# A change to a kernel

A Trainium2 kernel in raw Bass. Each change is traced through the code before it is run; then its result is given, and at the end why.

## The inputs

From the reference program:

~~~python
D_MODEL = 1024
BATCH = 1
SEQ = 512
DEPTH = 1
D_A = D_MODEL
K_A = 3
D_B = D_MODEL
K_B = 31
N_MEM = 256
N_HEADS = 4
HEAD_DIM = D_MODEL // N_HEADS
D_ATT = N_HEADS * HEAD_DIM
N_BRANCH = 3
D_FF = 2816
K_F = 3
EPS = 1e-6
IN_SPLITS = (3 * D_A, 3 * D_A + 2 * D_B, 3 * D_A + 2 * D_B + D_ATT)
D_IN = 3 * D_A + 2 * D_B + D_ATT + N_BRANCH * D_MODEL
N_MIXERS = 4
NEG = -1e30
BIG = 1e30
T5_BUCKETS = 32
T5_MAX_DIST = 128
ATTN_HEADS = 16
HEAD_DIM_2 = D_MODEL // ATTN_HEADS
KV_HEADS = 4
GQA = ATTN_HEADS // KV_HEADS
Q_BLOCK = 128
SWA_WINDOW = 128
RWKV_HEAD = 64
RWKV_HEADS = D_MODEL // RWKV_HEAD
RWKV_LORA_W = 64
RWKV_LORA_A = 64
RWKV_GN_EPS = 64e-5
NSA_CMP_LEN = 32
NSA_CMP_STRIDE = 16
NSA_CMP_HIDDEN = 128
NSA_SEL_LEN = 64
NSA_TOPK = 16
NSA_WINDOW = 512
NSA_SEL_QCHUNK = 64
LRU_WIDTH = 1280
LRU_BLOCKS = 16
LRU_BLOCK = LRU_WIDTH // LRU_BLOCKS
LRU_C = 8.0
CONV_WIDTH = 4
_drawn_inputs = setup_inputs
def setup_inputs(seed=0):
    out = dict(first_inputs(seed))
    for name, value in second_inputs(seed + 1).items():
        if name != "x":
            out[name + "_2"] = value
    return out
def setup_inputs(seed=0):
    import zlib
    import numpy as np
    out = dict(_drawn_inputs(seed))
    spreads = {}
    factors = {'norm_mix_g': 2.859,
     'norm_mem_g': 8.0,
     'b_gate': 8.0,
     'conv_b_bias': 4.177,
     'ln_b_g': 7.733,
     'ln_b_b': 8.0,
     'norm_ffn_g': 4.333,
     'norm_final_g': 2.913,
     'norm_g_2': 5.023,
     'a_sinks_2': 33.825}
    for name, (base, spread) in spreads.items():
        noise = np.random.default_rng([zlib.crc32(name.encode()), seed]).standard_normal(out[name].shape)
        drawn = base * np.exp(spread * noise) if base else spread * noise
        out[name] = __import__('jax').numpy.asarray(drawn.astype(out[name].dtype))
    for name, factor in factors.items():
        out[name] = (out[name] * factor).astype(out[name].dtype)
    return out
~~~

## The kernel

This version passes the check below. Parts that the changes do not touch are left out, as marked.

~~~python
from contextlib import ExitStack
import concourse.bass as bass
from concourse import mybir
F32 = mybir.dt.float32
F32R = mybir.dt.float32r
ALU = mybir.AluOpType
ACT = mybir.ActivationFunctionType
AX_X = mybir.AxisListType.X
P = 128
SEQ = 512
D = 1024
KT = D // P
MEM = 256
TAPS = 31
F_TILES = 22
HEADS_A, HEADS_B, KV_B = 4, 16, 4
WINDOW = 128
EPS = 1e-6
NEG = -1e30
UNIT = KT * P
SLOTS = 4
R_KV = 0
R_LONG = 4
R_Q = 8
R_SHORT = 10
R_MIX_A = 16
R_MIX_C = 20
R_MIX_B = 24
R_OUT = 28
R_UP = 30
R_DOWN = 41
R_QKV = 47
R_Z = 50
R_LAST = 52
ROUNDS = 54
DOWN_SKIPS = 4
LAST_BY_TILE = 5
CHUNKS = 4
CHUNK = UNIT // CHUNKS
CONV_LONG = (5, 4)
CONV_Q = 4
CONV_SHORT = (6, 0, 2, 6, 0, 3)
CONV_A = (6, 5)
CONV_ENDS = 3
LN_MEAN = 4
LN_CENTRE = {5: (0, 1), 6: (2, 3), 7: (4, 5), 8: (6, 7)}
LN_TOTAL = 9
LN_ROOT = 10
LN_TILES = {11: (0, 1), 12: (2, 3), 13: (4, 5), 14: (6, 7)}
Z_BANK = 3
PARAMS = {}
_at = 0
for _name, _n in (("g_mix", KT), ("g_mem", KT), ("long_w", KT * TAPS), ("long_b", KT), ("ln_g", KT), ("ln_b", KT),
                  ("gate_b", 3 * KT), ("short_w", 3 * KT), ("g_ffn", KT), ("ffn_w", 3 * 2 * F_TILES),
                  ("g_final", KT), ("g_second", KT), ("g_last", KT), ("sinks", HEADS_B)):
    PARAMS[_name] = _at
    _at += _n
N_PARAMS = _at
N_MEM, N_X, N_LN, N_FFN, N_FINAL, N_LAST = range(-2, 4)
def build(nc, weights, x, mem, params, consts, table, onehot, rows_g, out):
    with ExitStack() as ctx:
        base = 16512
        top = [0]
        def sb(name, shape, dt, kb=None):
            n = 4
            for v in shape[1:]:
                n *= v
            if kb is None:
                at = TEMPS + top[0]
                top[0] += (n + 31) // 32 * 32
            else:
                at = int(kb * 1024)
            return nc.alloc_sbuf_tensor_at(name, shape, dt, offset=base + at)
        TEMPS = 185 * 1024
        def sem(name):
            return ctx.enter_context(nc.semaphore(name))
        raw = [sb(f"w_raw{s}", [P, UNIT], F32, 4 * s) for s in range(SLOTS)]
        w_high = sb("w_high", [P, SLOTS, UNIT], F32R, 16)
        w_low = sb("w_low", [P, SLOTS, UNIT], F32R, 32)
        h_high = sb("h_high", [P, KT, SEQ], F32R, 48)
        h_low = sb("h_low", [P, KT, SEQ], F32R, 64)
        long_u = sb("long_u", [P, KT, SEQ + 1], F32, 80)
        x_in = sb("x_in", [P, KT, SEQ], F32, 97)
        q_high = sb("q_high", [P, KT, SEQ], F32R, 97)
# ... lines 85 to 104 left out
        x_sq = sb("x_sq", [P, KT, SEQ], F32, 64)
# ... lines 106 to 132 left out
        par = sb("par", [P, N_PARAMS], F32)
# ... lines 134 to 162 left out
        x_sum = part[:, 0, :]
# ... lines 164 to 167 left out
        def col(name, j):
            return par[:, bass.ds(j + PARAMS[name], 1)]
        acc = ctx.enter_context(nc.psum_tensor("acc", [P, SLOTS, SEQ], F32))
        side = ctx.enter_context(nc.psum_tensor("side", [P, 4, SEQ], F32))
        strip_dram = nc.dram_tensor("strip_dram", [HEADS_B, 3 * P], F32, kind="Internal")
        rows_dram = nc.dram_tensor("rows_dram", [P, HEADS_B * 3 * P], F32, kind="Internal")
        landed = [sem(f"weights_landed{s}") for s in range(SLOTS)]
        first_landed = [sem(f"first_landed{c}") for c in range(CHUNKS)]
        chunk_high = sem("chunk_high")
        chunk_low = sem("chunk_low")
        weight_high = sem("weight_high")
        weight_low = sem("weight_low")
# ... lines 180 to 182 left out
        x_again = sem("x_again")
        mem_landed = [sem(f"mem_landed{i}") for i in range(CHUNKS)]
        mem_squared = sem("mem_squared")
        mem_added = sem("mem_added")
        x_squared = sem("x_squared")
        x_added = sem("x_added")
        par_landed = sem("par_landed")
        consts_landed = sem("consts_landed")
        pads_set = sem("pads_set")
        zeros_set = sem("zeros_set")
        squared = sem("squared")
        square_added = sem("square_added")
        sum_cleared = sem("sum_cleared")
# ... lines 196 to 288 left out
        def uses(m, s):
            if not isinstance(m, int) or m < R_QKV:
                return m
            if m < R_LAST:
                return m - DOWN_SKIPS
            return R_Z - DOWN_SKIPS + m - R_LAST + (KT if s == Z_BANK else 0)
        def stats(norm, n):
            return (slice(4, 4 + n), 2) if norm == N_MEM else (slice(0, n), 3)
        def at_least(eng, s, n):
            if not isinstance(n, int) or n > 0:
                eng.wait_ge(s, n)
        def older(step):
            return sum(1 for t in range(step) if t % 8 >= 2)
        SILU_TILES = {2 * KT - 4: (0, 1, 2, 3, 4, 5), 2 * KT - 1: (6,)}
        GATE_TILES = {2 * KT - 2: (0, 1), 2 * KT - 1: (2, 3)}
        def take_window(act, it):
            p, n = it // 4, it % 4
            act.wait_ge(sw_pv, it + 1)
            act.activation(o2[:, 4 * p:4 * p + 4, n * P:(n + 1) * P],
                           acc[:, 2, :].rearrange("p (r c) -> p r c", r=4), ACT.Copy).then_inc(sw_out, 1)
        block = ctx.enter_context(nc.Block())
        @block.sync
        def _(sp):
            for c in range(CHUNKS):
                at = c * CHUNK
                for s in range(2):
                    sp.dma_start(raw[s][:, at:at + CHUNK], weights[s, :, at:at + CHUNK]).then_inc(first_landed[c], 16)
            for s in range(2, SLOTS):
                sp.dma_start(raw[s][:, :], weights[s]).then_inc(landed[s], 16)
            def load(m, s):
                sp.wait_ge(weight_low, 4 * m + (s - 3))
                sp.dma_start(raw[s][:, :], weights[4 * m + s]).then_inc(landed[s], 16)
            def load_x(i):
                sp.dma_start(x_in[:, 2 * i:2 * i + 2, :], x[:, 2 * i:2 * i + 2, :]).then_inc(x_landed[i], 16)
            load_x(0)
            load_x(1)
            load(1, 0)
            load(1, 1)
            load_x(2)
            load(1, 2)
            load(1, 3)
            load_x(3)
            with sp.Fori(2, ROUNDS) as m:
                for s in range(SLOTS):
                    load(m, s)
            for t in range(4):
                sp.wait_ge(result_ready, t + 1)
                sp.dma_start(out[t * P:(t + 1) * P, 0:SEQ], result[:, t, 0:SEQ]).then_inc(stored, 16)
            sp.wait_ge(stored, 16 * 8)
        @block.gpsimd
        def _(pool):
            pool.memset(conv_sum, 0.0).then_inc(zeros_set, 1)
            pool.dma_start(ones, consts[:, 0:P]).then_inc(consts_landed, 16)
            pool.dma_start(ident, consts[:, P:2 * P]).then_inc(consts_landed, 16)
            pool.memset(long_u[:, :, 0:1], 0.0).then_inc(pads_set, 1)
            for k in range(1, KT):
                pool.wait_ge(x_squared, k + 1)
                at_least(pool, x_added, k - 1)
                pool.tensor_tensor(x_sum, x_sum if k > 1 else x_sq[:, 0, :], x_sq[:, k, :], ALU.add)\
                    .then_inc(x_added, 1)
            pool.wait_ge(ln_low, KT)
            pool.dma_start(x1[:, :, :], x).then_inc(x_again, 16)
            pool.wait_ge(ffn_low, F_TILES)
            pool.dma_start(table_sb, table).then_inc(tables_landed, 16)
            pool.dma_start(onehot_sb, onehot[0:32, :]).then_inc(tables_landed, 16)
            pool.dma_start(neg_sb, onehot[32:48, :]).then_inc(tables_landed, 16)
            pool.wait_ge(strip_ready, 1)
            pool.dma_start(strip_dram[:, :], strip).then_inc(strip_stored, 16)
            pool.wait_ge(strip_stored, 16)
            row = HEADS_B * 3 * P
            pool.dma_start(rows_dram[:, :], bass.AP(strip_dram, 0, [[0, P], [1, row]])).then_inc(strip_stored, 16)
            pool.wait_ge(strip_stored, 32)
            toeplitz = bass.AP(rows_dram, P - 1, [[row - 1, P], [3 * P, HEADS_B], [1, 2 * P]])
            pool.wait_ge(unit_done, 4 * R_QKV)
            pool.dma_start(g_final_rows[:, :], bass.AP(rows_g.tensor, 0, [[0, P], [1, D]])).then_inc(rows_landed, 16)
            pool.dma_start(bias[:, :, :], toeplitz).then_inc(bias_landed, 16)
            pool.wait_ge(bias_landed, 16)
            pool.wait_ge(sw_step, 6 * 2 * KT)
            pool.dma_start(g_last_rows[:, :], bass.AP(rows_g.tensor, D, [[0, P], [1, D]])).then_inc(rows_landed, 16)
            pool.wait_ge(rows_landed, 32)
        @block.scalar
        def _(act):
            def round_high(m, s):
                if isinstance(m, int) and m >= ROUNDS:
                    return
                act.wait_ge(landed[s], 16 * m + (16 if s >= 2 else 0))
                at_least(act, unit_done, 4 * m + (s - 3))
                act.activation(w_high[:, s, :], raw[s][:, :], ACT.Copy).then_inc(weight_high, 1)
            def ahead(m, s):
                round_high(m + (s + 2) // 4, (s + 2) % 4)
            def squares(norm, k, src, width, *waits):
                n = KT * norm + k
                for w in waits:
                    act.wait_ge(*w)
                at_least(act, square_added, n - 1)
                act.activation(square[:, k % 2, 0:width], src, ACT.Square).then_inc(squared, 1)
            def root(norm, n=SEQ // P):
                cols, _ = stats(norm, n)
                act.wait_ge(recip_done, norm + 3)
                act.activation(root_col[:, cols], stat_col[:, cols], ACT.Sqrt).then_inc(root_done, 1)
            def high_tiles(first, high, width):
                for k in range(KT):
                    act.wait_ge(scaled, first - KT + k + 1)
                    act.activation(high[:, k, :], part[:, k % 2, 0:width], ACT.Copy).then_inc(act_high, 1)
            def gate_of(m, half, bias_col=None):
                act.wait_ge(unit_done, 4 * m + (2 * half + 1))
                at_least(act, taken[2 * half + 1], m)
                act.activation(gate[:, half, :], acc[:, 2 * half, :], ACT.Sigmoid,
                               bias=0.0 if bias_col is None else bias_col).then_inc(taken[2 * half], 1)
            def x_high(k):
                act.wait_ge(scaled, k + 1)
                act.activation(h_high[:, k, :], part[:, k % 2, :], ACT.Copy).then_inc(act_high, 1)
            def load_memory(c):
                act.dma_start(mem_in[:, 2 * c:2 * c + 2, :], mem[:, 2 * c:2 * c + 2, :]).then_inc(mem_landed[c], 16)
            load_memory(0)
            act.dma_start(par[:, :], params).then_inc(par_landed, 16)
            for c in range(1, CHUNKS):
                load_memory(c)
            for c in range(CHUNKS):
                act.wait_ge(first_landed[c], 32)
                for s in range(2):
                    at = c * CHUNK
                    act.activation(w_high[:, s, at:at + CHUNK], raw[s][:, at:at + CHUNK], ACT.Copy)\
                       .then_inc(chunk_high if c < CHUNKS - 1 else weight_high, 1)
                if c == 0:
                    act.wait_ge(par_landed, 16)
                act.wait_ge(mem_landed[c], 16)
                for k in range(2 * c, 2 * c + 2):
                    act.activation(mem_high[:, k, :], mem_in[:, k, :], ACT.Copy, scale=col("g_mem", k))\
                       .then_inc(act_high, 1)
            def unit_high(*units):
                for i in units:
                    round_high(i // 4, i % 4)
            def mem_squares(c):
                act.activation(mem_sq[:, c, :].rearrange("p (a b) -> p a b", a=2), mem_in[:, 2 * c:2 * c + 2, :],
                               ACT.Square).then_inc(mem_squared, 1)
            def x_squares(i):
                act.wait_ge(x_landed[i], 16)
                for k in (2 * i, 2 * i + 1):
                    act.activation(x_sq[:, k, :], x_in[:, k, :], ACT.Square).then_inc(x_squared, 1)
            def take_values(v):
                act.wait_ge(unit_done, 2 * SLOTS + 2 * v + 2)
                for t in range(2):
                    src = side[:, v, 2 * P * t:2 * P * (t + 1)] if v < 2 else acc[:, 2 * (v - 2) + t, 0:2 * P]
                    act.activation(v_mem[:, t, 2 * P * v:2 * P * (v + 1)], src, ACT.Copy,
                                   scale=root_col[:, 4 + t:5 + t]).then_inc(taken[2 * (v % 2) + t], 1)
            unit_high(2)
            mem_squares(0)
            mem_squares(1)
            unit_high(3)
            mem_squares(2)
            mem_squares(3)
            x_squares(0)
            unit_high(4, 5)
            x_squares(1)
            unit_high(6)
            x_squares(2)
            unit_high(7)
            x_squares(3)
            unit_high(8)
            root(N_MEM, MEM // P)
            unit_high(9, 10, 11)
            root(N_X)
            for k in range(2):
                x_high(k)
            take_values(0)
            unit_high(12, 13)
            for k in range(2, 5):
                x_high(k)
            take_values(1)
            unit_high(14, 15)
            for k in range(5, KT):
                x_high(k)
            take_values(2)
            unit_high(16, 17)
            take_values(3)
            for s in range(SLOTS):
                act.wait_ge(taken[s], 2)
            with act.Fori(R_LONG, R_Q) as m:
                for s in range(SLOTS):
                    ahead(m, s)
                    if s % 2 == 1:
                        gate_of(m, s // 2)
# ... lines 472 to 519 left out
            def mix_round(m, first, branch, extra=None):
                for s in range(SLOTS):
                    ahead(m, s)
                    if s % 2 == 1:
                        gate_of(m, s // 2, col("gate_b", 2 * m + (s // 2 - 2 * first + KT * branch)))
                    if extra:
                        extra(m, s)
            def merge_high(m, s):
                if s % 2 == 1:
                    j = 2 * m + (s // 2 - 2 * R_MIX_B)
                    act.wait_ge(merge_done, j + (KT + 1))
                    act.activation(m_high[:, j, :], merged[:, j, :], ACT.Copy).then_inc(merged_high, 1)
            with act.Fori(R_MIX_A, R_MIX_C) as m:
                mix_round(m, R_MIX_A, 0)
            def ln_work(m, s):
# ... lines 535 to 540 left out
                for k in LN_TILES.get(i, ()):
                    act.wait_ge(ln_scaled, k + 1)
                    act.activation(part[:, k % 2, :], part[:, k % 2, :], ACT.Silu, bias=col("ln_b", k),
                                   scale=col("ln_g", k)).then_inc(ln_silu, 1)
                    act.wait_ge(ln_silu, k + 1)
                    act.activation(yb_high[:, k, :], part[:, k % 2, :], ACT.Copy).then_inc(ln_high, 1)
# ... lines 547 to 550 left out
            def residual_round(m, first, norm, src, gained=False):
                for s in range(SLOTS):
                    ahead(m, s)
                    n = 4 * m + (s - 4 * first)
                    act.wait_ge(taken[s], uses(first, s) + 1 + (m - first))
                    at_least(act, square_added, n + (KT * norm - 1))
                    act.activation(square[:, s % 2, :], src[:, n, :], ACT.Square).then_inc(squared, 1)
                    if gained:
                        act.activation(xg_high[:, n, :], src[:, n, :], ACT.Copy, scale=col("g_ffn", n))\
                           .then_inc(gained_high, 1)
# ... lines 561 to 621 left out
            def exps(step):
                lo = 0 if step % 8 >= 2 else P
                pr, sm = sw_probs[step % 3], sw_small[step % 3]
                act.wait_ge(sw_minus, step + 1)
                act.wait_ge(sw_step, 6 * step + 6)
                for r in range(4):
                    act.activation(pr[:, r, lo:], pr[:, r, lo:], ACT.Exp, bias=sm[:, 0, r:r + 1],
                                   accum_out=sm[:, 1, r:r + 1]).then_inc(sw_exp, 1)
                act.activation(sm[:, 2, :], sm[:, 2, :], ACT.Exp).then_inc(sw_exp, 1)
            def gate_high(k):
                act.wait_ge(gated, k + 1)
                act.activation(o2_high[:, k, :], part[:, k % 2, :], ACT.Copy).then_inc(gated_high, 1)
            def silus(tiles):
                for k in tiles:
                    act.wait_ge(taken[Z_BANK], uses(R_Z, 0) + k + 1)
                    act.activation(z[:, k, :], z[:, k, :], ACT.Silu).then_inc(z_silu, 1)
# ... lines 638 to 689 left out
        def _(pe):
            def product(m, s, moving, width=SEQ, blocks=range(KT), bank=None, first=True, last=True,
                        used=None, ready=None, skip=0, ends=True):
                bank = s if bank is None else bank
                pe.wait_ge(weight_low, 4 * m + (s + 1))
                if first:
                    at_least(pe, taken[bank], uses(m, bank) if used is None else used)
# ... lines 697 to 705 left out
            def two(m, s, moving, ready, width=SEQ, between={}):
                for i in range(2):
                    pe.wait_ge(weight_low, 4 * m + (s + i + 1))
                    at_least(pe, taken[s + i], uses(m, s + i))
                for k in range(KT):
# ... lines 711 to 713 left out
                    for i in range(2):
# ... lines 715 to 718 left out
                        if k == KT - 1:
                            mm.then_inc(unit_done, 1)
            def rows(m, s, still, tiles, of=None):
                pe.wait_ge(weight_low, 4 * m + (s + 2))
                for i in range(2):
                    at_least(pe, taken[s + i], uses(m, s + i))
# ... lines 725 to 734 left out
            def total(norm, width):
                if norm == N_MEM:
                    pe.wait_ge(mem_added, CHUNKS)
                elif norm == N_X:
                    pe.wait_ge(x_added, KT - 1)
                else:
                    pe.wait_ge(square_added, KT * (norm + 1))
                bank = stats(norm, 1)[1]
                sums = x_sum if norm == N_X else sum_sq
                for t in range(width // P):
                    mm = pe.matmul(side[:, bank, t:t + 1], sums[:, t * P:(t + 1) * P], ones[:, 0:1],
                                   start=True, stop=True)
                mm.then_inc(stat_done, 1)
            def spread(norm, width):
                pe.wait_ge(root_done, norm + 3)
                cols, bank = stats(norm, width // P)
                for t in range(width // P):
                    mm = pe.matmul(side[:, bank, t * P:(t + 1) * P], root_col[:, cols][:, t:t + 1].broadcast_to((P, P)), ident,
                                   start=True, stop=True)
                mm.then_inc(rstd_ready, 1)
            h = (h_high, h_low)
            memory = (mem_high, mem_low)
            def key_part(i, k):
                s, at = i % 4, MEM * (i // 4)
                for w, v in ((w_high, 0), (w_high, 1), (w_low, 0)):
                    mm = pe.matmul(acc[:, s, at:at + MEM], w[:, s, k * P:(k + 1) * P], memory[v][:, k, :],
                                   start=k == 0 and w is w_high and v == 0, stop=k == KT - 1 and w is w_low)
                if k == KT - 1:
                    mm.then_inc(unit_done, 1)
            def key_unit(i):
                pe.wait_ge(weight_low, i + 1)
                for k in range(KT):
                    key_part(i, k)
            def value_rows(v, t):
                m, s = R_KV + 2 + v // 2, 2 * (v % 2)
                pe.wait_ge(weight_low, 4 * m + s + 2)
                if v >= 2:
                    pe.wait_ge(taken[s + t], m)
                dst = side[:, v, 2 * P * t:2 * P * (t + 1)] if v < 2 else acc[:, s + t, 0:2 * P]
                for k in range(KT):
                    for o, w in ((mem_high, w_high), (mem_high, w_low), (mem_low, w_high)):
                        mm = pe.matmul(dst, o[:, k, t * P:(t + 1) * P], w[:, s:s + 2, k * P:(k + 1) * P],
                                       start=k == 0 and o is mem_high and w is w_high,
                                       stop=k == KT - 1 and o is mem_low)
                if t == 1:
                    mm.then_inc(unit_done, 2)
            pe.wait_ge(zeros_set, 1)
            for width in (SEQ, SEQ, SEQ, MEM):
                pe.matmul(side[:, 3, 0:width], conv_sum[:, 0:P], conv_sum[:, 0:width], start=True, stop=True)
            for k in range(KT):
                c = k // 2
                if k % 2 == 0 and c < CHUNKS - 1:
                    pe.wait_ge(chunk_low, 2 * c + 2)
                if k == 2 * CHUNKS - 2:
                    pe.wait_ge(weight_low, 2)
                pe.wait_ge(act_low, k + 1)
                for i in range(2):
                    key_part(i, k)
            for i in range(2, 6):
                key_unit(i)
            pe.wait_ge(consts_landed, 32)
            total(N_MEM, MEM)
            key_unit(6)
            spread(N_MEM, MEM)
            key_unit(7)
            total(N_X, SEQ)
            value_rows(0, 0)
            spread(N_X, SEQ)
            value_rows(0, 1)
            for v in range(1, 4):
                for t in range(2):
                    value_rows(v, t)
            two(R_LONG, 0, h, (act_low, KT))
# ... lines 808 to 854 left out
            def mix_round(m, moving):
                for s in range(SLOTS):
                    product(m, s, h if s % 2 == 0 else moving)
# ... lines 858 to 888 left out
            def down_body(i):
                for e in range(12):
                    m, s = 3 * i + (R_DOWN + e // 4), e % 4
                    blocks = (range(0, 8), range(8, 15), range(15, 22))[e % 3]
                    if e < 3:
                        pe.wait_ge(ffn_low, blocks[-1] + 1)
                    product(m, s, (f_high, f_low), blocks=blocks, bank=e // 3, first=e % 3 == 0,
                            last=e % 3 == 2, used=i + R_DOWN)
# ... lines 897 to 915 left out
            def turn_x(n):
                t, half = n // 2, n % 2
                at_least(pe, y_ready, n - 1)
                for c in range(4):
                    mm = pe.transpose(side[:, n % 2, c * P:(c + 1) * P], x2[:, 4 * half + c, t * P:(t + 1) * P], ident)
                mm.then_inc(y_turned, 1)
# ... lines 922 to 932 left out
            def window_of(step):
                n = step % 8 // 2
                return step // 8, step % 2, n, (0, 1) if n else (1,)
            def scores(step):
                p, half, n, blocks = window_of(step)
                at_least(pe, sw_step, 6 * (step - 2) + 4)
                for i in range(2):
                    for e in range(2):
                        at = 64 * e
                        mm = pe.matmul(side[:, 2 * (step % 2) + e, MEM * i + P * blocks[0]:MEM * i + MEM],
                                       q2[at:at + 64, 4 * p + 2 * half + i, n * P:(n + 1) * P],
                                       k2[at:at + 64, p, (n - 1 + blocks[0]) * P:(n + 1) * P], start=True, stop=True)
                mm.then_inc(sw_scores, 1)
            def turn(step):
                blocks = window_of(step)[3]
                pe.wait_ge(sw_ready, step + 1)
                at_least(pe, sw_own_turned, step)
                at_least(pe, sw_older_turned, older(step))
                for b in blocks:
                    for r in range(4):
                        mm = pe.transpose(acc[:, b, r * P:(r + 1) * P], sw_probs[step % 3][:, r, b * P:(b + 1) * P],
                                          ident)
                mm.then_inc(sw_turned, 1)
# ... lines 956 to 989 left out
            def last(k, t, half):
                s, bank = k % 4, (acc if t < 2 else side)[:, 2 * (t % 2) + half, :]
                for o, w in ((o2_high, w_high), (o2_high, w_low), (o2_low, w_high)):
                    mm = pe.matmul(bank, o[:, k, t * P:(t + 1) * P], w[:, s, half * SEQ:(half + 1) * SEQ],
                                   start=k == 0 and o is o2_high and w is w_high, stop=k == KT - 1 and o is o2_low)
                return mm
            pe.wait_ge(sw_step, 6 * 2 * KT)
            for k in range(LAST_BY_TILE):
                pe.wait_ge(weight_low, 4 * R_LAST + k + 1)
                pe.wait_ge(gated_low, k + 1)
                for t in (2, 3, 0, 1):
# ... lines 1001 to 1008 left out
                mm.then_inc(unit_done, 1)
            pe.wait_ge(weight_low, 4 * R_LAST + KT)
            pe.wait_ge(gated_low, KT)
            for t in range(4):
# ... lines 1013 to 1017 left out
        def _(dve):
            def take_low(m, s):
                if isinstance(m, int) and m >= ROUNDS:
                    return
                dve.wait_ge(weight_high, 4 * m + (s + 1))
                dve.tensor_tensor(w_low[:, s, :], raw[s][:, :], w_high[:, s, :].bitcast(F32), ALU.subtract)\
                   .then_inc(weight_low, 1)
            def ahead(m, s):
                take_low(m + (s + 2) // 4, (s + 2) % 4)
            def clear_sum(n):
                dve.memset(sum_sq[:, :], 0.0).then_inc(sum_cleared, 1)
            def add_square(norm, k, slot, width=SEQ):
                n = k + KT * norm
                dve.wait_ge(squared, n + 1)
                at_least(dve, square_added, n)
                dve.wait_ge(sum_cleared, norm + 1)
                dve.tensor_tensor(sum_sq[:, 0:width], sum_sq[:, 0:width], square[:, slot, 0:width], ALU.add)\
                   .then_inc(square_added, 1)
            def mean_square(norm, width):
                n = width // P
                cols, bank = stats(norm, n)
                dve.wait_ge(stat_done, norm + 3)
                dve.tensor_scalar(stat_col[:, cols], side[:, bank, 0:n], 1.0 / D, EPS, ALU.mult, ALU.add)\
                   .then_inc(stat_read, 1)
                dve.wait_ge(stat_read, norm + 3)
                dve.reciprocal(stat_col[:, cols], stat_col[:, cols]).then_inc(recip_done, 1)
                if norm >= N_LN:
                    clear_sum(norm + 1)
            def scale_tile(first, k, src, gain, width):
                dve.scalar_tensor_tensor(part[:, k % 2, 0:width], src, col(gain, k), side[:, 3, 0:width],
                                         ALU.mult, ALU.mult).then_inc(scaled, 1)
            def low_tile(first, k, high, low, width):
                dve.wait_ge(act_high, first + k + 1)
                dve.tensor_tensor(low[:, k, :], part[:, k % 2, 0:width], high[:, k, :].bitcast(F32), ALU.subtract)\
                   .then_inc(act_low, 1)
            def scale_all(norm, first, src, gain, high, low, width):
                dve.wait_ge(rstd_ready, norm + 3)
                for k in range(KT):
                    at_least(dve, act_low, first + k - 1)
                    scale_tile(first, k, src[:, k, :], gain, width)
                    if k:
                        low_tile(first, k - 1, high, low, width)
                low_tile(first, KT - 1, high, low, width)
            taps = list(range(1, TAPS)) + [0]
            def conv(tile, ops):
                for n in ops:
# ... lines 1064 to 1069 left out
                    w = col("long_w", TAPS * tile + (TAPS - 1 - shift))
                    if n == 0:
                        dve.wait_ge(taken[1 + 2 * (tile % 2)], R_LONG + tile // 2 + 1)
                        at_least(dve, conv_step, 32 * tile)
                        dve.tensor_scalar(conv_acc, long_u[:, tile, 0:SEQ], w, col("long_b", tile),
                                          ALU.mult, ALU.add).then_inc(conv_step, 1)
                    elif shift:
                        dve.wait_ge(conv_step, 32 * tile + n)
                        dve.scalar_tensor_tensor(conv_acc[:, shift:SEQ], long_u[:, tile, 1:SEQ + 1 - shift], w,
                                                 conv_acc[:, shift:SEQ], ALU.mult, ALU.add).then_inc(conv_step, 1)
                    else:
                        dve.wait_ge(conv_step, 32 * tile + n)
                        dve.scalar_tensor_tensor(long_u[:, tile, 1:SEQ + 1], long_u[:, tile, 1:SEQ + 1], w,
                                                 conv_acc, ALU.mult, ALU.add).then_inc(conv_step, 1)
            for c in range(CHUNKS):
                for s in range(2):
                    at = c * CHUNK
                    if c < CHUNKS - 1:
                        dve.wait_ge(chunk_high, 2 * c + s + 1)
                    else:
                        dve.wait_ge(weight_high, s + 1)
                    dve.tensor_tensor(w_low[:, s, at:at + CHUNK], raw[s][:, at:at + CHUNK],
                                      w_high[:, s, at:at + CHUNK].bitcast(F32), ALU.subtract)\
                       .then_inc(chunk_low if c < CHUNKS - 1 else weight_low, 1)
                dve.wait_ge(par_landed, 16)
                for k in range(2 * c, 2 * c + 2):
                    dve.wait_ge(act_high, k + 1)
                    dve.scalar_tensor_tensor(mem_low[:, k, :], mem_in[:, k, :], col("g_mem", k),
                                             mem_high[:, k, :].bitcast(F32), ALU.mult, ALU.subtract)\
                       .then_inc(act_low, 1)
            def unit_low(*units):
                for i in units:
                    take_low(i // 4, i % 4)
            def add_mem_squares(c):
                dve.wait_ge(mem_squared, c + 1)
                at_least(dve, mem_added, c - 1)
                dve.tensor_tensor(sum_sq[:, :], sum_sq[:, :] if c > 1 else mem_sq[:, 0, :], mem_sq[:, c, :], ALU.add)\
                   .then_inc(mem_added, 1)
            def take_k(*tiles):
                for k in tiles:
                    dve.wait_ge(unit_done, 4 + k % 4 + 1)
                    dve.tensor_tensor(k_mem[:, k, :], acc[:, k % 4, MEM * (k // 4):MEM * (k // 4 + 1)], rstd_mem,
                                      ALU.mult).then_inc(taken[k % 4], 1)
            def x_tiles(*tiles):
                for k in tiles:
                    if k > 1:
                        dve.wait_ge(act_low, KT + k - 1)
                    scale_tile(KT, k, x_in[:, k, :], "g_mix", SEQ)
                    if k:
                        low_tile(KT, k - 1, h_high, h_low, SEQ)
            unit_low(2)
            add_mem_squares(1)
            unit_low(3)
            add_mem_squares(2)
            add_mem_squares(3)
            dve.wait_ge(mem_added, CHUNKS - 1)
            dve.tensor_tensor(sum_sq[:, 0:MEM], sum_sq[:, 0:MEM], sum_sq[:, MEM:2 * MEM], ALU.add)\
               .then_inc(mem_added, 1)
            unit_low(4, 5, 6, 7, 8)
            mean_square(N_MEM, MEM)
            unit_low(9)
            dve.wait_ge(rstd_ready, 1)
            dve.tensor_copy(rstd_mem, side[:, 2, 0:MEM]).then_inc(rstd_mem_kept, 1)
            dve.wait_ge(rstd_mem_kept, 1)
            take_k(0, 4, 1, 5)
            unit_low(10)
            take_k(2, 6)
            unit_low(11)
            mean_square(N_X, SEQ)
            take_k(3, 7)
            dve.wait_ge(rstd_ready, 2)
            x_tiles(0, 1, 2)
            unit_low(12, 13)
            x_tiles(3, 4, 5)
            unit_low(14, 15)
            x_tiles(6, 7)
            low_tile(KT, KT - 1, h_high, h_low, SEQ)
            unit_low(16, 17)
            dve.wait_ge(pads_set, 1)
            dve.wait_ge(zeros_set, 1)
            steps = TAPS + 1
            def conv_by(n, at=[0]):
                for _ in range(n):
                    conv(at[0] // steps, [at[0] % steps])
                    at[0] += 1
# ... lines 1155 to 1265 left out
            def conv_part(m, s):
                conv_by(CONV_A[s % 2])
# ... lines 1268 to 1298 left out
            def merge_low(m, s):
                if s % 2 == 1:
                    j = 2 * m + (s // 2 - 2 * R_MIX_B)
                    dve.wait_ge(merged_high, j + 1)
                    dve.tensor_tensor(m_low[:, j, :], merged[:, j, :], m_high[:, j, :].bitcast(F32), ALU.subtract)\
                       .then_inc(merged_low, 1)
# ... lines 1305 to 1307 left out
            def residual_round(m, first, norm, dst, src, gained=False):
                for s in range(SLOTS):
                    ahead(m, s)
                    n = 4 * m + (s - 4 * first)
                    dve.wait_ge(unit_done, 4 * m + (s + 1))
                    dve.tensor_tensor(dst[:, n, :], acc[:, s, :], src[:, n, :], ALU.add).then_inc(taken[s], 1)
                    add_square(norm, n, s % 2)
                    if gained:
                        dve.wait_ge(gained_high, n + 1)
                        dve.scalar_tensor_tensor(xg_low[:, n, :], dst[:, n, :], col("g_ffn", n),
                                                 xg_high[:, n, :].bitcast(F32), ALU.mult, ALU.subtract)\
                           .then_inc(gained_low, 1)
# ... lines 1320 to 1396 left out
            def root_times(k):
                dve.wait_ge(unit_done, 4 * R_QKV + k + 1)
                dst, scale = (q2[:, k, :], 1.0 / 8) if k < KT else (k2[:, k - KT, :], 1.0)
                dve.scalar_tensor_tensor(dst, acc[:, k % 4, :], scale, rstd2, ALU.mult, ALU.mult)\
                   .then_inc(taken[k % 4], 1)
# ... lines 1402 to 1454 left out
            def normalised(step):
                lo = 0 if step % 8 >= 2 else P
                pr, sm = sw_probs[step % 3], sw_small[step % 3]
                dve.wait_ge(sw_exp, 5 * step + 5)
                dve.tensor_tensor(sm[:, 4, :], sm[:, 1, :], sm[:, 2, :], ALU.add).then_inc(sw_sum, 1)
                dve.wait_ge(sw_sum, step + 1)
                dve.reciprocal(sm[:, 4, :], sm[:, 4, :]).then_inc(sw_recip, 1)
                dve.wait_ge(sw_recip, step + 1)
                dve.tensor_tensor(pr[:, :, lo:], pr[:, :, lo:],
                                  sm[:, 4, :].unsqueeze(2).broadcast_to((P, 4, 2 * P - lo)), ALU.mult)\
                   .then_inc(sw_ready, 1)
            def gate_tile(k):
                dve.wait_ge(z_silu, k + 1)
                dve.wait_ge(sw_out, 4 * (k // 4) + 4)
                at_least(dve, gated_low, k - 1)
                dve.tensor_tensor(part[:, k % 2, :], o2[:, k, :], z[:, k, :], ALU.mult).then_inc(gated, 1)
            def gated_low_of(k):
                dve.wait_ge(gated_high, k + 1)
                dve.tensor_tensor(o2_low[:, k, :], part[:, k % 2, :], o2_high[:, k, :].bitcast(F32), ALU.subtract)\
                   .then_inc(gated_low, 1)
            def gate_result(j):
                dve.wait_ge(unit_done, 4 * R_Z + j + 1)
                dve.tensor_tensor(z[:, j, :], acc[:, Z_BANK, :], rstd2, ALU.mult).then_inc(taken[Z_BANK], 1)
# ... lines 1478 to 1511 left out
            for t in range(4):
# ... lines 1513 to 1522 left out
                dve.tensor_scalar(last_sum[:, t, 2:3], last_sum[:, t, 0:1], last_sum[:, t, 1:2], EPS * D,
                                  ALU.add, ALU.add).then_inc(last_step, 1)
                dve.wait_ge(last_step, 2 * t + 1)
                dve.reciprocal(last_sum[:, t, 3:4], last_sum[:, t, 2:3]).then_inc(last_step, 1)
# ... lines 1527 to 1543 left out
def kernel(**inputs):
# ... lines 1545 to 1548 left out
    def units(w):
        n = w.shape[1] // P
        return w.reshape(KT, P, n, P).transpose(2, 1, 0, 3).reshape(n, P, UNIT)
    def pairs(u, v):
        return np.stack([u, v], 1).reshape(-1, P, UNIT)
# ... lines 1554 to 1567 left out
    weights = np.concatenate([
        units(a["w_kv"][0]), pairs(ug, u), wq,
        np.stack([gc, v, gb], 1).reshape(-1, P, UNIT),
        pairs(g0, units(a["w_a_out"][0])), pairs(g2, units(a["w_att_out"][0])), pairs(g1, units(a["w_b_out"][0])),
        units(a["w_o"][0]), pairs(w_up[:F_TILES], w_up[F_TILES:]), down_units.reshape(-1, P, UNIT),
        units(qkv), units(w_z), w_last.reshape(KT, P, D),
    ])
    def channels(t):
        return np.ascontiguousarray(t.reshape(-1, KT, P).transpose(2, 1, 0))
    def cols(t):
        t = np.atleast_2d(t)
        return t.reshape(t.shape[0], -1, P).transpose(2, 1, 0).reshape(P, -1)
    params = np.concatenate([
        cols(a["norm_mix_g"][0]), cols(a["norm_mem_g"][0]), cols(a["conv_b_w"][0]), cols(a["conv_b_bias"][0]),
        cols(a["ln_b_g"][0]), cols(a["ln_b_b"][0]), cols(a["b_gate"][0]), cols(a["conv_a_w"][0]),
        cols(a["norm_ffn_g"][0]), cols(a["conv_ffn_w"][0]), cols(a["norm_final_g"]), cols(a["norm_g_2"][0]),
        cols(a["final_g_2"]),
        np.broadcast_to(a["a_sinks_2"][0].reshape(2, 2, 2, 2).transpose(0, 2, 1, 3).reshape(-1), (P, HEADS_B)),
    ], 1)
    arrays = {
# ... lines 1588 to 1597 left out
    args = [nc.dram_tensor(n, v.shape, mybir.dt.from_np(v.dtype), kind="ExternalInput").ap()
            for n, v in arrays.items()]
    out = nc.dram_tensor("out", (SEQ, D), F32, kind="ExternalOutput").ap()
# ... lines 1601 to 1605 left out
~~~

## The check

Each version is built for the chip and then run in the instruction-level simulator with its race detector on. The run must end, and the outputs must be finite and agree with the reference within bounds. A version can fail by a data race, a semaphore race, a deadlock, NaN or inf, wrong values, a read of memory that it has not written, or a refusal by the build. The simulator fills memory that was never written with NaN and refuses most reads of bytes that still belong to an earlier tile.

## Change 1, to the kernel above

~~~diff
--- before.py
+++ after.py
@@ -36,6 +36,7 @@
 DOWN_SKIPS = 4
 LAST_BY_TILE = 5
 CHUNKS = 4
+EARLY = 3
 CHUNK = UNIT // CHUNKS
 CONV_LONG = (5, 4)
 CONV_Q = 4
@@ -50,7 +51,7 @@
 Z_BANK = 3
 PARAMS = {}
 _at = 0
-for _name, _n in (("g_mix", KT), ("g_mem", KT), ("long_w", KT * TAPS), ("long_b", KT), ("ln_g", KT), ("ln_b", KT),
+for _name, _n in (("g_mem", KT), ("g_mix", KT), ("long_w", KT * TAPS), ("long_b", KT), ("ln_g", KT), ("ln_b", KT),
                   ("gate_b", 3 * KT), ("short_w", 3 * KT), ("g_ffn", KT), ("ffn_w", 3 * 2 * F_TILES),
                   ("g_final", KT), ("g_second", KT), ("g_last", KT), ("sinks", HEADS_B)):
     PARAMS[_name] = _at
@@ -75,6 +76,7 @@
         def sem(name):
             return ctx.enter_context(nc.semaphore(name))
         raw = [sb(f"w_raw{s}", [P, UNIT], F32, 4 * s) for s in range(SLOTS)]
+        raw_all = sb("raw_all", [P, SLOTS, UNIT], F32, 0)
         w_high = sb("w_high", [P, SLOTS, UNIT], F32R, 16)
         w_low = sb("w_low", [P, SLOTS, UNIT], F32R, 32)
         h_high = sb("h_high", [P, KT, SEQ], F32R, 48)
@@ -186,6 +188,7 @@
         mem_added = sem("mem_added")
         x_squared = sem("x_squared")
         x_added = sem("x_added")
+        gain_landed = sem("gain_landed")
         par_landed = sem("par_landed")
         consts_landed = sem("consts_landed")
         pads_set = sem("pads_set")
@@ -311,9 +314,10 @@
         def _(sp):
             for c in range(CHUNKS):
                 at = c * CHUNK
-                for s in range(2):
-                    sp.dma_start(raw[s][:, at:at + CHUNK], weights[s, :, at:at + CHUNK]).then_inc(first_landed[c], 16)
-            for s in range(2, SLOTS):
+                sp.dma_start(raw_all[:, 0:EARLY, at:at + CHUNK],
+                             weights[0:EARLY, :, at:at + CHUNK].rearrange("u p c -> p u c"))\
+                  .then_inc(first_landed[c], 16)
+            for s in range(EARLY, SLOTS):
                 sp.dma_start(raw[s][:, :], weights[s]).then_inc(landed[s], 16)
             def load(m, s):
                 sp.wait_ge(weight_low, 4 * m + (s - 3))
@@ -326,8 +330,8 @@
             load(1, 1)
             load_x(2)
             load(1, 2)
+            load_x(3)
             load(1, 3)
-            load_x(3)
             with sp.Fori(2, ROUNDS) as m:
                 for s in range(SLOTS):
                     load(m, s)
@@ -341,11 +345,6 @@
             pool.dma_start(ones, consts[:, 0:P]).then_inc(consts_landed, 16)
             pool.dma_start(ident, consts[:, P:2 * P]).then_inc(consts_landed, 16)
             pool.memset(long_u[:, :, 0:1], 0.0).then_inc(pads_set, 1)
-            for k in range(1, KT):
-                pool.wait_ge(x_squared, k + 1)
-                at_least(pool, x_added, k - 1)
-                pool.tensor_tensor(x_sum, x_sum if k > 1 else x_sq[:, 0, :], x_sq[:, k, :], ALU.add)\
-                    .then_inc(x_added, 1)
             pool.wait_ge(ln_low, KT)
             pool.dma_start(x1[:, :, :], x).then_inc(x_again, 16)
             pool.wait_ge(ffn_low, F_TILES)
@@ -371,7 +370,7 @@
             def round_high(m, s):
                 if isinstance(m, int) and m >= ROUNDS:
                     return
-                act.wait_ge(landed[s], 16 * m + (16 if s >= 2 else 0))
+                act.wait_ge(landed[s], 16 * m + (16 if s >= EARLY else 0))
                 at_least(act, unit_done, 4 * m + (s - 3))
                 act.activation(w_high[:, s, :], raw[s][:, :], ACT.Copy).then_inc(weight_high, 1)
             def ahead(m, s):
@@ -401,17 +400,18 @@
             def load_memory(c):
                 act.dma_start(mem_in[:, 2 * c:2 * c + 2, :], mem[:, 2 * c:2 * c + 2, :]).then_inc(mem_landed[c], 16)
             load_memory(0)
-            act.dma_start(par[:, :], params).then_inc(par_landed, 16)
+            act.dma_start(par[:, 0:KT], params[:, 0:KT]).then_inc(gain_landed, 16)
             for c in range(1, CHUNKS):
                 load_memory(c)
+            act.dma_start(par[:, KT:N_PARAMS], params[:, KT:N_PARAMS]).then_inc(par_landed, 16)
             for c in range(CHUNKS):
-                act.wait_ge(first_landed[c], 32)
-                for s in range(2):
+                act.wait_ge(first_landed[c], 16)
+                for s in range(EARLY):
                     at = c * CHUNK
                     act.activation(w_high[:, s, at:at + CHUNK], raw[s][:, at:at + CHUNK], ACT.Copy)\
                        .then_inc(chunk_high if c < CHUNKS - 1 else weight_high, 1)
                 if c == 0:
-                    act.wait_ge(par_landed, 16)
+                    act.wait_ge(gain_landed, 16)
                 act.wait_ge(mem_landed[c], 16)
                 for k in range(2 * c, 2 * c + 2):
                     act.activation(mem_high[:, k, :], mem_in[:, k, :], ACT.Copy, scale=col("g_mem", k))\
@@ -432,22 +432,20 @@
                     src = side[:, v, 2 * P * t:2 * P * (t + 1)] if v < 2 else acc[:, 2 * (v - 2) + t, 0:2 * P]
                     act.activation(v_mem[:, t, 2 * P * v:2 * P * (v + 1)], src, ACT.Copy,
                                    scale=root_col[:, 4 + t:5 + t]).then_inc(taken[2 * (v % 2) + t], 1)
-            unit_high(2)
-            mem_squares(0)
-            mem_squares(1)
             unit_high(3)
-            mem_squares(2)
-            mem_squares(3)
+            for c in range(CHUNKS):
+                mem_squares(c)
+            unit_high(4)
             x_squares(0)
-            unit_high(4, 5)
+            unit_high(5)
             x_squares(1)
             unit_high(6)
             x_squares(2)
             unit_high(7)
             x_squares(3)
-            unit_high(8)
+            unit_high(8, 9)
             root(N_MEM, MEM // P)
-            unit_high(9, 10, 11)
+            unit_high(10, 11)
             root(N_X)
             for k in range(2):
                 x_high(k)
@@ -457,10 +455,11 @@
                 x_high(k)
             take_values(1)
             unit_high(14, 15)
-            for k in range(5, KT):
+            for k in range(5, 7):
                 x_high(k)
+            unit_high(16, 17)
             take_values(2)
-            unit_high(16, 17)
+            x_high(7)
             take_values(3)
             for s in range(SLOTS):
                 act.wait_ge(taken[s], 2)
@@ -784,20 +783,20 @@
             for k in range(KT):
                 c = k // 2
                 if k % 2 == 0 and c < CHUNKS - 1:
-                    pe.wait_ge(chunk_low, 2 * c + 2)
+                    pe.wait_ge(chunk_low, EARLY * (c + 1))
                 if k == 2 * CHUNKS - 2:
-                    pe.wait_ge(weight_low, 2)
+                    pe.wait_ge(weight_low, EARLY)
                 pe.wait_ge(act_low, k + 1)
-                for i in range(2):
+                for i in range(EARLY):
                     key_part(i, k)
-            for i in range(2, 6):
+            for i in range(EARLY, 6):
                 key_unit(i)
             pe.wait_ge(consts_landed, 32)
             total(N_MEM, MEM)
             key_unit(6)
-            spread(N_MEM, MEM)
             key_unit(7)
             total(N_X, SEQ)
+            spread(N_MEM, MEM)
             value_rows(0, 0)
             spread(N_X, SEQ)
             value_rows(0, 1)
@@ -1082,16 +1081,16 @@
                         dve.scalar_tensor_tensor(long_u[:, tile, 1:SEQ + 1], long_u[:, tile, 1:SEQ + 1], w,
                                                  conv_acc, ALU.mult, ALU.add).then_inc(conv_step, 1)
             for c in range(CHUNKS):
-                for s in range(2):
+                for s in range(EARLY):
                     at = c * CHUNK
                     if c < CHUNKS - 1:
-                        dve.wait_ge(chunk_high, 2 * c + s + 1)
+                        dve.wait_ge(chunk_high, EARLY * c + s + 1)
                     else:
                         dve.wait_ge(weight_high, s + 1)
                     dve.tensor_tensor(w_low[:, s, at:at + CHUNK], raw[s][:, at:at + CHUNK],
                                       w_high[:, s, at:at + CHUNK].bitcast(F32), ALU.subtract)\
                        .then_inc(chunk_low if c < CHUNKS - 1 else weight_low, 1)
-                dve.wait_ge(par_landed, 16)
+                dve.wait_ge(gain_landed, 16)
                 for k in range(2 * c, 2 * c + 2):
                     dve.wait_ge(act_high, k + 1)
                     dve.scalar_tensor_tensor(mem_low[:, k, :], mem_in[:, k, :], col("g_mem", k),
@@ -1117,34 +1116,46 @@
                     scale_tile(KT, k, x_in[:, k, :], "g_mix", SEQ)
                     if k:
                         low_tile(KT, k - 1, h_high, h_low, SEQ)
-            unit_low(2)
+            def add_x_squares(*tiles):
+                for k in tiles:
+                    dve.wait_ge(x_squared, k + 1)
+                    at_least(dve, x_added, k - 1)
+                    dve.tensor_tensor(x_sum, x_sum if k > 1 else x_sq[:, 0, :], x_sq[:, k, :], ALU.add)\
+                       .then_inc(x_added, 1)
+            unit_low(3)
             add_mem_squares(1)
-            unit_low(3)
             add_mem_squares(2)
+            unit_low(4)
             add_mem_squares(3)
             dve.wait_ge(mem_added, CHUNKS - 1)
             dve.tensor_tensor(sum_sq[:, 0:MEM], sum_sq[:, 0:MEM], sum_sq[:, MEM:2 * MEM], ALU.add)\
                .then_inc(mem_added, 1)
-            unit_low(4, 5, 6, 7, 8)
+            unit_low(5)
+            add_x_squares(1, 2)
+            unit_low(6)
+            add_x_squares(3, 4)
+            unit_low(7)
             mean_square(N_MEM, MEM)
-            unit_low(9)
+            add_x_squares(5, 6, 7)
+            unit_low(8, 9)
+            mean_square(N_X, SEQ)
+            dve.wait_ge(par_landed, 16)
             dve.wait_ge(rstd_ready, 1)
             dve.tensor_copy(rstd_mem, side[:, 2, 0:MEM]).then_inc(rstd_mem_kept, 1)
             dve.wait_ge(rstd_mem_kept, 1)
             take_k(0, 4, 1, 5)
-            unit_low(10)
-            take_k(2, 6)
-            unit_low(11)
-            mean_square(N_X, SEQ)
-            take_k(3, 7)
+            unit_low(10, 11)
             dve.wait_ge(rstd_ready, 2)
-            x_tiles(0, 1, 2)
+            x_tiles(0, 1)
+            take_k(2, 6, 3, 7)
+            x_tiles(2)
             unit_low(12, 13)
             x_tiles(3, 4, 5)
             unit_low(14, 15)
-            x_tiles(6, 7)
+            x_tiles(6)
+            unit_low(16, 17)
+            x_tiles(7)
             low_tile(KT, KT - 1, h_high, h_low, SEQ)
-            unit_low(16, 17)
             dve.wait_ge(pads_set, 1)
             dve.wait_ge(zeros_set, 1)
             steps = TAPS + 1
@@ -1578,7 +1589,7 @@
         t = np.atleast_2d(t)
         return t.reshape(t.shape[0], -1, P).transpose(2, 1, 0).reshape(P, -1)
     params = np.concatenate([
-        cols(a["norm_mix_g"][0]), cols(a["norm_mem_g"][0]), cols(a["conv_b_w"][0]), cols(a["conv_b_bias"][0]),
+        cols(a["norm_mem_g"][0]), cols(a["norm_mix_g"][0]), cols(a["conv_b_w"][0]), cols(a["conv_b_bias"][0]),
         cols(a["ln_b_g"][0]), cols(a["ln_b_b"][0]), cols(a["b_gate"][0]), cols(a["conv_a_w"][0]),
         cols(a["norm_ffn_g"][0]), cols(a["conv_ffn_w"][0]), cols(a["norm_final_g"]), cols(a["norm_g_2"][0]),
         cols(a["final_g_2"]),
~~~

### Trace

1. Hunks in order.
 - `EARLY = 3`. `PARAMS` and `params` swap `g_mem` and `g_mix`.
 - `raw_all` is laid over `raw[0..3]` at 0 KiB, and `gain_landed` is new.
 - SP: each chunk is one DMA for units 0 to 2; unit 3 stays whole; `load_x(3)` goes before `load(1, 3)`.
 - Pool: the `x_sum` adds are removed.
 - ACT: `landed` threshold, `par` DMA split, three-unit chunk loop, reordered `unit_high`, `mem_squares`, `x_high`, `take_values`.
 - PE: three interleaved key units; `spread(N_MEM)` after `total(N_X)`.
 - DVE: three-unit chunk loop, `add_x_squares`, reordered `unit_low`, `take_k`, `x_tiles`, `mean_square`; `par_landed` waited once.

2. Chunk DMA shapes. `raw_all[:, 0:EARLY, at:at + CHUNK]` is 128 x 3 x 256, and `weights[0:EARLY, ...].rearrange("u p c -> p u c")` gives the same. Partitions come from dim 0, and the later step of 1024 elements stays inside the 4096-element row. Unit s lands at byte 4096·s, which is `raw[s]`, so the write is under another name but on the right bytes. Each `first_landed[c]` gets one 16 and is waited at 16, a full count. The Trainium skill's DMA page says only the full increment means all data has landed, and that holds here.

3. `landed` counts. For s=2 the first load is now `load(1, 2)`, giving 16; `16 * m + (16 if s >= EARLY else 0)` at m=1 is 16. For s=3, m=0 needs 16 and m=1 needs 32. Both agree.

4. Is a raw slot overwritten too early? `load(1, 0)` waits for `weight_low` 1, `load(1, 2)` for 3. DVE's last chunk raises 1, 2, 3 after `weight_high` 1, 2, 3. Those follow the ACT reads, which follow `first_landed[3]`. DVE's queue is in order, so chunks 0 to 2 have also been read.

5. Chunk semaphores. ACT raises `chunk_high` to 9. DVE waits `EARLY * c + s + 1`: 1, 2, 3 for c=0 and 7, 8, 9 for c=2. PE waits for `chunk_low` 3 at k=0, 6 at k=2, 9 at k=4, and `weight_low` 3 at k=6. Blocks k of 128 columns lie in chunk k//2, so every read of `w_low` is covered, unit 2 included. Units 0, 1, 2 accumulate in banks 0, 1, 2, so no start flag clears another open group. `unit_done` rises in unit order at k=7.

6. Parameters. With `g_mem` first, columns 0 to 7 are covered by `gain_landed`, and both lists swapped. The first `g_mix` read, in `x_tiles(0, 1)`, follows DVE's `dve.wait_ge(par_landed, 16)`. ACT no longer waits for `par_landed`: does it read `par` beyond column 7 unordered? Its next printed reads are in mix rounds, after `x_high` waited for `scaled`, raised by DVE after that wait. The order is transitive.

7. `x_sum` on DVE. k=1 waits `x_squared` 2 and writes `part[:, 0]`; k=2 waits `x_added` 1; k=7 waits 6. Total 7, which is `KT - 1` in `total(N_X)`. The same-engine read after write carries a semaphore each time, as the Trainium skill's Vector page requires. `x_sq` shares bytes with `h_low`; the first `low_tile` write comes after `rstd_ready` 2, after PE saw `x_added` 7. `scale_tile` 0 overwrites `part[:, 0]` only after the same wait, so PE has read `x_sum`.

8. Statistics and banks. `total(N_MEM)` uses side bank 2, `total(N_X)` bank 3. DVE takes `stat_done` 1, then 2. `spread(N_MEM)` writes bank 2 after `root_done` 1, which follows DVE's read. The copy to `rstd_mem` waits for `rstd_ready` 1. `spread(N_X)` writes bank 3 after `root_done` 2. `value_rows(0, 0)` writes bank 0 only. No two engines share a bank unordered.

9. Is there a cycle, since DVE now does `mean_square(N_X)` before the `rstd_mem` copy? `total(N_X)` needs `x_added` 7 and unit 7. Unit 7 needs `weight_low` 8; DVE does `unit_low(7)` and all adds earlier. `mean_square(N_MEM)` sits after `unit_low(7)`; PE reaches `total(N_MEM)` after unit 5, with `mem_added` 4 already raised. DVE's 8 and 9 need ACT's `unit_high(8, 9)`, with `unit_done` 5 and 6: met after unit 5. ACT's root for memory follows 9 and needs `recip_done` 1. Then 10 and 11 need `unit_done` 7 and 8, both before `spread(N_MEM)`. Root for x needs `recip_done` 2, raised before DVE waits on `rstd_ready` 1. PE's `value_rows(0, 0)` needs `weight_low` 10, already there. This stretch flows.

10. Middle stretch. `x_tiles(0, 1)` needs `x_high(0)`, next on ACT after `root(N_X)`. `take_k(2, 6, 3, 7)` needs `unit_done` up to 8. `take_values(0)` needs 10, with no DVE condition left. Rounds 12 and 13 need `unit_done` 9 and 10. `x_high(2)` needs `scaled` 3, from `x_tiles(2)` before DVE waits on round 12. `x_tiles(3, 4, 5)` need `x_high` up to 4, all before `take_values(1)`. That one needs 12, from `weight_low` 12.

11. Last trips. Rounds 14 and 15 need `unit_done` 11 and 12. `x_high(5)` needs `scaled` 6, `x_high(6)` needs 7, raised by `x_tiles(6)` ahead of `unit_low(16, 17)`. Rounds 16 and 17 need `unit_done` 13 and 14, from `value_rows(2)`: `weight_low` 14 and `taken[0]`, `taken[1]` at 3. Then `x_tiles(7)` raises `scaled` 8 for `x_high(7)`, having waited for `act_low` 14, which tile 5 supplied. `take_values(3)` needs 16: `weight_low` 16 and `taken[2]`, `taken[3]` at 3. No cycle.

12. Can `taken[2] >= 3` be met by the wrong increments after moving `take_k`? The sources before that wait are `take_k(2)`, `take_k(6)` and `take_values(1)`. `take_values(3)` comes only after `unit_done` 16, behind the wait. ACT reaches `take_values(1)` after `scaled` 5, behind both `take_k`. For banks 0 and 1, `take_values(0)` follows `scaled` 2, behind `take_k(0, 4, 1, 5)`. All three increments are needed, so the wait is exact.

13. SP order. `load_x(3)` now starts after `weight_low` 3 instead of 4. It fills `x_in` tiles 6 and 7, and ACT waits `x_landed[3]`; DVE follows through `x_squared`. Whether some unprinted buffer shares those bytes, or whether `rstd_mem` or `k_mem` shares bytes with `part` or h tiles now written before `take_k(2, 6, 3, 7)`, rests on left-out allocation lines.

14. Weighing. Counts, queue order and aliases that are printed all close. The riskiest new access is the DVE accumulation in `part[:, 0]` over `x_sq`, closed by `pe.wait_ge(x_added, KT - 1)` and `dve.wait_ge(rstd_ready, 2)`. The remaining risk is hidden placement around the delayed `take_k`. The forecast is a pass.

Verdict before the run: it passes the check (chance of passing: 87 in 100).

### Result

The version read memory that it had not written, or went out of bounds.

~~~text
RuntimeError: Attempt to read data for sbuf tensor w_raw0_49 (id: 6) accessed memory that's potentially conflicting with
  - raw_all_53 (line 74, 
~~~

## Trying a fix

The message names the tensor being read, `w_raw0`, and the one it conflicts with, `raw_all`; it is cut after "line 74, ". `raw_all` and `raw[0..3]` are separate allocations over the same 16 KiB. SP's chunk DMA writes units 0 to 2 through `raw_all[:, 0:EARLY, at:at + CHUNK]`. After `first_landed[c]`, ACT reads `raw[s][:, at:at + CHUNK]`, with slot 0 first, so bytes owned by `raw_all` are read under the name `w_raw0`. Equal addresses, as in step 2, do not satisfy this rule. Slots 1 and 2, and DVE's subtractions, make the same slip. A repair needs each read to go through the same allocation that last wrote its bytes. Making `raw` a list of views of `raw_all` mends all readers and later loads at once and keeps the merged DMA.

~~~diff
--- before.py
+++ after.py
@@ -76,6 +76,6 @@
         def sem(name):
             return ctx.enter_context(nc.semaphore(name))
-        raw = [sb(f"w_raw{s}", [P, UNIT], F32, 4 * s) for s in range(SLOTS)]
         raw_all = sb("raw_all", [P, SLOTS, UNIT], F32, 0)
+        raw = [raw_all[:, s, :] for s in range(SLOTS)]
         w_high = sb("w_high", [P, SLOTS, UNIT], F32R, 16)
         w_low = sb("w_low", [P, SLOTS, UNIT], F32R, 32)
~~~

Every printed `raw[s]` access now belongs to `raw_all`, at unchanged addresses: 4 slots of 4096 bytes. Slicing such a view again is already done with `x_sum`, so the later `[:, at:at + CHUNK]` should build. No semaphore or count moves. The remaining risk is a fault that the early stop hid, chiefly left-out placement: if `rstd_mem` shares bytes with `part`, the delayed `take_k(2, 6, 3, 7)` would read overwritten values. A pass is more likely. Chance of passing: 80 in 100.

The patched version passed the check.

The run confirms that one owner for the raw slots is enough to pass, with the delayed `take_k` calls and the earlier `load_x(3)` left in place; no run tested those alone, and none was on a chip. The patch only quiets the check: addresses, waits and transfers stay as they were. It gives up nothing of the change. The forecast's doubt about `rstd_mem` was a guess at left-out lines.

## Why change 1 failed

The deciding rule comes from the check's text: the simulator refuses most reads of bytes that still belong to an earlier tile, so an owner is tracked as well as an address. In the passing kernel each `raw[s]` was both written and read under its own name.

A chip should be unharmed (not run). Unit s lands at byte 4096·s, and ACT waits for the full increment, which the Trainium skill's DMA page takes as all data landed.

On a chip. Only the checker objects to this; by the code and the pages no harm to the result on a chip follows (not run).

The trace in hindsight. Step 2 saw the second name and closed the point with "but on the right bytes". It took matching addresses to be enough. Asking who had written `raw[0]` under that name before ACT's first chunk read would have given no one.

Step 7 met another overlay, `x_sq` with `h_low`, but each is written under its own name before it is read, so that pattern gave no cover for `raw_all`. Step 14 then repeated the error with "aliases that are printed all close".

Step 13 left the placement around the delayed `take_k` open; the patched version keeps that order and passed. The recounts in steps 3 to 5 and 7 to 12 (`landed`, `chunk_low`, `x_added`, `taken`, `unit_done`) hold against the printed code. Step 9's "already there" is too strong: nothing orders `weight_low` 10 before PE reaches that wait, but DVE raises it without needing anything on PE later than `total(N_MEM)`, so no cycle follows.

To carry over. When a change adds a second allocation over existing bytes, check for each read that the bytes were last written through the same allocation; views of one allocation count as one. Equal addresses and a correct semaphore wait do not satisfy this simulator.
